# A change to a kernel

A Trainium2 kernel in raw Bass. Each change is traced through the code before it is run; then its result is given, and at the end why.

## The inputs

From the reference program:

~~~python
D_MODEL = 1024
BATCH = 1
SEQ = 256
DEPTH = 1
CHUNK = 64
EPS = 1e-6
N_BRANCH = 2
CONV_DIM = D_MODEL
CONV_WIDTH = 3
SSM_EXPAND = 2
D_SSM = SSM_EXPAND * D_MODEL
SSM_HEAD_DIM = 64
SSM_HEADS = D_SSM // SSM_HEAD_DIM
SSM_GROUPS = 8
SSM_STATE = 128
SSM_CONV_WIDTH = 4
SSM_CONV_DIM = D_SSM + 2 * SSM_GROUPS * SSM_STATE
DT_MIN = 1e-3
DT_MAX = 1e-1
D_FF = 4 * D_MODEL
N_MOD = 6
HEAD_DIM = 64
FOX_HEADS = 8
DIFF_HEADS = 4
FOX_WIDTH = FOX_HEADS * HEAD_DIM
DIFF_WIDTH = DIFF_HEADS * 2 * HEAD_DIM
MIX_WIDTH = FOX_WIDTH + DIFF_WIDTH
IN_WIDTH = 3 * FOX_WIDTH + FOX_HEADS + 3 * DIFF_WIDTH
D_FF_2 = ((8 * D_MODEL // 3 + 255) // 256) * 256
BLOCK_Q = 128
_drawn_inputs = setup_inputs
def setup_inputs(seed=0):
    out = dict(first_inputs(seed))
    for name, value in second_inputs(seed + 1).items():
        if name != "x":
            out[name + "_2"] = value
    return out
def setup_inputs(seed=0):
    import zlib
    import numpy as np
    out = dict(_drawn_inputs(seed))
    spreads = {}
    factors = {'ssm_conv_b': 8.0,
     'd_skip': 7.037,
     'ssm_norm_w': 3.275,
     'ln1_g_2': 8.0,
     'ln2_g_2': 8.0,
     'b_f_2': 8.0,
     'fox_qk_g_2': 8.0,
     'diff_qk_g_2': 8.0,
     'diff_lam_2': 3.197,
     'diff_norm_g_2': 26.428}
    for name, (base, spread) in spreads.items():
        noise = np.random.default_rng([zlib.crc32(name.encode()), seed]).standard_normal(out[name].shape)
        drawn = base * np.exp(spread * noise) if base else spread * noise
        out[name] = __import__('jax').numpy.asarray(drawn.astype(out[name].dtype))
    for name, factor in factors.items():
        out[name] = (out[name] * factor).astype(out[name].dtype)
    return out
~~~

## The kernel

This version passes the check below. Parts that the changes do not touch are left out, as marked.

~~~python
from contextlib import ExitStack
import numpy as np
import concourse.bass as bass
from concourse import mybir
F32 = mybir.dt.float32
F32R = mybir.dt.float32r
I32 = mybir.dt.int32
ALU = mybir.AluOpType
ACT = mybir.ActivationFunctionType
AX_X = mybir.AxisListType.X
P = 128
T = 256
# ... lines 13 to 15 left out
KB = D // P
# ... lines 17 to 27 left out
NRAW, NHL, NACC, NF = 3, 3, 3, 4
# ... lines 29 to 32 left out
NAT = 2
# ... lines 34 to 45 left out
def plan():
# ... lines 47 to 82 left out
    for j in range(4):
        add("o2", j, "w_out_2", 0, D, j * CW, CW, MX)
# ... lines 85 to 98 left out
    for n, s in enumerate(steps):
        if s.kind in ("xbc", "up", "dq", "o2", "gt") and s.j == 0:
# ... lines 101 to 105 left out
    for n, s in enumerate(steps):
# ... lines 107 to 110 left out
        for nb in range(NB):
# ... lines 112 to 119 left out
        if s.group == 2:
            spare[n + 1] = [None, {"dq": "M2", "o2": "M3"}.get(s.kind, "M0")]
# ... lines 122 to 135 left out
    at = 0
    for name in ("ln1", "ln2", "b_ada", "b_ada_2"):
        v = w[name].reshape(-1, P)
        rows[0, at:at + len(v)] = v
        at += len(v)
    at = 0
    for name in ("conv_w", "ssm_norm_w", "final_norm", "ln1_g_2", "ln2_g_2", "ssm_conv_b"):
        v = w[name].reshape(-1, P)
        rows[1, at:at + len(v)] = v
        at += len(v)
    for name in ("fox_qk_g_2", "diff_qk_g_2"):
        v = w[name][0]
        rows[1, at:at + 2, 0:HD] = v
        rows[1, at:at + 2, HD:P] = v
        at += 2
    rows[1, at:at + 1] = w["diff_norm_g_2"]
    rows[2] = w["ssm_conv_w"].reshape(P, P)
    cols = rows.transpose(2, 0, 1).reshape(P, 3 * P)
    vec = np.concatenate([w[name].reshape(-1) for name in ("dt_bias", "a_log", "d_skip", "b_f_2", "diff_lam_2")])
    return np.concatenate([cols, np.broadcast_to(vec, (P, N_VEC))], axis=1)
def build(nc, a, out):
    steps = plan()
    NS = len(steps)
    first = {}
    for n, s in enumerate(steps):
        first.setdefault((s.kind, s.j, s.k), n)
    start_of = {}
    for n, s in enumerate(steps):
        start_of.setdefault(s.kind, n)
    QK_ORDER = [(s.kind, s.j) for s in steps if s.kind in ("dq", "dk", "fq", "fk")]
# ... lines 166 to 171 stand in the diff
    G0, D0 = start_of["gt"], start_of["d2"]
    UP_QUIET = range(start_of["wo"] + 1, U0 + 3)
    col_step = [n for n in range(C0, C0 + C2COL - 7) for _ in range(1 + (n in DOUBLE))]
    assert len(col_step) == C2COL
    col_step += [n for n in range(C0 + C2COL - 7 + C2_GAP, I0 - 2) if n not in UP_QUIET for _ in range(1 + (n in DOUBLE))]
    col_step += [G0 + 3 + k for k in range(NCOL - len(col_step))]
    col_at = {}
    for m, n in enumerate(col_step):
        col_at.setdefault(n, []).append(m)
    C2_AT = col_step[C2COL]
    FG_COLS = sum(n < start_of["fg"] for n in col_step)
    def col_ready(c):
        return col_step[c - NB * NA0 - 1] + 2
    MOD1_AT = col_ready(40)
    MOD2_AT, MOD3_AT, MOD4_AT = W0, col_ready(64), col_ready(88)
    assert MOD1_AT < start_of["wo"] and MOD3_AT < W0 and MOD4_AT < start_of["o2"] and col_step[-1] + 2 < D0
    LATE = {}
    for k, kind in enumerate(("up", "gt")):
        for m in range(2):
            LATE[start_of[kind] + m] = 2 * k + m
    LATE_NORM = (1, 4)
    SUM_AT = (3, 7)
    GAIN_AT = {1: 1, 2: 2, 4: 3}
    NARROW, N_SETTLE = 32, 6
    N_AHEAD = 5
    SETTLE_AT = {start_of["gs"] + 2: "M4", U0 + 6: "M1", G0 + 5: "M1"}
    S_AT = {8: 0, 10: 1, 12: 2, 14: 3, 16: 4, 18: 5, 20: 6, 22: 7}
    T_AT = {11: 0, 13: 1, 15: 2, 17: 3, 19: 4, 20: 5, 21: 6, 22: 7, 23: 8, 24: 9, 25: 10, 26: 11}
    PV_AT = {20: (0,), 21: (1,), 22: (2,), 23: (3,), 25: (4, 5), 26: (6, 7), 27: (8, 9), 28: (10, 11)}
    FG = start_of["fg"]
# ... lines 202 to 213 left out
    with ExitStack() as ctx, ExitStack() as programs:
# ... lines 215 to 222 left out
        S = Sems()
        raw = sb("raw", [P, NRAW, KB, CW])
# ... lines 225 to 347 left out
        def dest(i):
            for base, hi, lo, n0 in ((HID2, hidh, hidl, 0), (U4, uh, ul, 0), (MX, mxh, mxl, None), (U3, uh, ul, 0),
                                     (HID, hidh, hidl, 0), (U2, uh, ul, 0), (MG, ych, ycl, 0), (YS, ysh, ysl, 0),
                                     (YC, ych, ycl, 0), (U1, uh, ul, 0)):
                if i >= base:
# ... lines 353 to 355 left out
                    return hi[:, b, :], lo[:, b, :]
# ... lines 357 to 359 left out
        def rank(n):
            return n - (n > FG)
        def step_at(r):
            return r + (r >= FG)
        def weights(n):
            if n == FG:
                return fg_hi[:, :, :], fg_lo[:, :, :]
            return (w[:, rank(n) % NHL, 0:steps[n].kts, 0:steps[n].cols] for w in (w_hi, w_lo))
        def raw_of(n):
            if n == 0:
                return first_w[:, :, :]
            if n == FG:
                return fg_raw[:, :, :]
            return raw[:, (rank(n) - 1) % NRAW, 0:steps[n].kts, 0:steps[n].cols]
        def raw_name(n):
            if n == FG:
                return "fg_in"
            return f"raw_in{(rank(n) - 1) % NRAW}" if n else "first_in"
        def wait_raw(eng, n):
            eng.wait_ge(S(raw_name(n)), 16 * ((rank(n) - 1) // NRAW + 1) if n and n != FG else 16)
        N_FIRST = 7
        N_CONST = 29
        def drained(s, nb):
            i = NB * s.j + nb
            if s.kind in ("dq", "dk", "fq", "fk"):
                return "qk_raw", NB * QK_ORDER.index((s.kind, s.j)) + nb + 1
            return {
# ... lines 387 to 389 left out
                "wo": ("x_ready", i + 1), "dn": ("x_ready", KB + i + 1), "o2": ("x_ready", 3 * KB + i + 1),
# ... lines 391 to 416 left out
        def split_late(n):
            return I0 <= n < start_of["o2"]
        def adds_tokens(n):
            return steps[n].kind in ("wo", "o2") and steps[n].j > 0
# ... lines 421 to 431 left out
                eng.wait_ge(S("acc_ready"), steps[n].g + NB)
            else:
                eng.wait_ge(S("part_done"), unfinished[n + 1])
        block = programs.enter_context(nc.Block())
        @block.sync
        def _(sp):
            sp.dma_start(cact[:, :], a["c_rows"][0:1, :].to_broadcast([P, D])).then_inc(S("c_in"), 16)
            sp.dma_start(par_all[:, :], a["params"]).then_inc(S("par_in"), 16)
            sp.dma_start(xT[:, :, :], a["x"].rearrange("p (k t) -> p k t", t=T)).then_inc(S("x_in"), 16)
            for item in stream:
                kind, n = item
                if kind == "c2":
                    sp.wait_ge(S("col_sum"), C2COL)
                    sp.dma_start(cact[:, :], a["c_rows"][1:2, :].to_broadcast([P, D])).then_inc(S("c2_in"), 16)
                    continue
                if kind == "col":
                    if n >= 2:
                        sp.wait_ge(S("col_sum"), n - 1)
                    sp.dma_start(colw[:, n % 2, :], a["ada_cols"][n]).then_inc(S(f"col_in{n % 2}"), 16)
                    continue
                if kind == "ada":
                    sp.dma_start(ada_w[:, n, :, :], a["ada_tiles"][n].rearrange("p (b k) -> p b k", k=D))\
                      .then_inc(S(f"ada_in{n}"), 16)
                    continue
                if kind == "dt":
                    sp.wait_ge(S("ada_sum"), NB * 7)
                    sp.dma_start(dt_raw[:, :, :], a["dt_w"].rearrange("p (k c) -> p k c", c=HEADS)).then_inc(S("dt_in"), 16)
                    continue
                if n == FG:
# ... lines 461 to 466 stand in the diff
                src = a["tiles"][s.tile] if s.full else a[f"rest{s.tile}"]
                sp.dma_start(raw_of(n), src.rearrange("p (k c) -> p k c", c=s.cols)).then_inc(S(raw_name(n)), 16)
            for b in range(KB):
                sp.wait_ge(S("x_ready"), 4 * KB + b + 1)
                sp.dma_start(out[:, b * T:(b + 1) * T], xT[:, b, :]).then_inc(S("out_done"), 16)
            sp.wait_ge(S("out_done"), 16 * KB)
        @block.gpsimd
        def _(pool):
            pool.memset(ident[:, :], 0.0).then_inc(S("pc"), 1)
            pool.memset(ones[:, :], 1.0).then_inc(S("pc"), 1)
            pool.memset(blk64[:, :], 0.0).then_inc(S("pc"), 1)
            pool.memset(tri[:, :], 1.0).then_inc(S("pc"), 1)
            pool.memset(mask_st[:, :], 0.0).then_inc(S("pc"), 1)
            pool.memset(mask_ts[:, :], 0.0).then_inc(S("pc"), 1)
            pool.memset(eps[:, 0:1], EPS).then_inc(S("pc"), 1)
            pool.memset(stg[:, :, 0:3], 0.0).then_inc(S("pc"), 1)
            distf = ex[:, 0, :]
            disti = ex[:, 1, :].bitcast(I32)
            pool.iota(disti[:, 0:P], pattern=[[1, P]], base=0, channel_multiplier=-1).then_inc(S("pc"), 1)
            pool.iota(disti[:, P:3 * P], pattern=[[1, T]], base=-P, channel_multiplier=-1).then_inc(S("pc"), 1)
            pool.wait_ge(S("pc"), 10)
            pool.affine_select(out=ident[:, :], in_=ident[:, :], compare_op=ALU.not_equal, fill=1.0, base=0,
                               pattern=[[-1, P]], channel_multiplier=1).then_inc(S("pc"), 1)
            for i, o in enumerate((0, HD)):
                pool.wait_ge(S("pc"), 11 + i)
                pool.memset(blk64[o:o + HD, o:o + HD], 1.0).then_inc(S("pc"), 1)
            pool.wait_ge(S("pc"), 13)
            pool.affine_select(out=tri[:, :], in_=tri[:, :], compare_op=ALU.is_ge, fill=0.0, base=0,
                               pattern=[[1, T]], channel_multiplier=-1).then_inc(S("pc"), 1)
# ... lines 496 to 525 left out
                            pool.wait_ge(S("xsum_done"), SUMS[{2: 1, 4: 2}[n]])
                    else:
                        first = rt[:, x, :]
                        pool.wait_ge(S("sq_added"), added_at(n, b - 1, x) + 1)
                    pool.tensor_tensor(rt[:, x, :], first, sq[:, k % 4, :], ALU.add).then_inc(S("sq_added"), 1)
            def lo_part(i):
                hi, lo = dest(i)
                pool.wait_ge(S("act_hi"), i + 1)
                pool.tensor_tensor(lo, uf[:, i, :] if i < YC else fr[:, i % NF, :], hi.bitcast(F32), ALU.subtract).then_inc(S("act_lo"), 1)
            def attn_slot(at):
                for c in PV_AT.get(at - 2, ()):
                    if c < 4:
                        lo_part(MX + c)
                for c in PV_AT.get(at, ()):
                    if c >= 4 and c % 2:
                        lo_part(MX + 4 + (c - 4) // 2)
            def gx_lo(norm, b):
                k = LATE_NORM.index(norm)
                c = k * KB + b
                pool.wait_ge(S("gx_hi"), c + 1)
                if b == 0:
                    pool.wait_ge(S("sh_hi"), k + 1)
                    pool.tensor_tensor(gxl[:, :, T:NX], SH[norm].unsqueeze(2).to_broadcast([P, KB, 2]),
                                       gxh[:, :, T:NX].bitcast(F32), ALU.subtract)
                pool.tensor_tensor(gxl[:, b, 0:T], cct[:, b % 2, :], gxh[:, b, 0:T].bitcast(F32), ALU.subtract)\
                    .then_inc(S("gx_lo"), 1)
            pool.wait_ge(S("xroot"), 1)
            pool.wait_ge(S("ada_sum"), NB)
            for b in range(KB):
                pool.tensor_tensor(uf[:, b, :], xT[:, b, :], rt[:, 0, :], ALU.mult).then_inc(S("f_ready"), 1)
# ... lines 556 to 563 stand in the diff
                    if s.kind == "cb":
                        lo_part(YC + NB * s.j + nb)
                    q = NB * (n - SCAN0) + nb
                    if 0 <= q < HEADS:
# ... lines 568 to 573 stand in the diff
                    pool.wait_ge(S("zsq"), NB * zs)
                    pool.tensor_tensor(sq[:, k, :], sq[:, k, :], sq[:, k + 1, :], ALU.add).then_inc(S("zpair"), 1)
                if 0 <= zs < 8:
                    for nb in range(NB):
                        b = NB * zs + nb
                        pool.wait_ge(S("sz_done"), b + 1)
                        pool.wait_ge(S("yadd_done"), b + 1)
                        pool.tensor_tensor(xs[:, b, :], xs[:, b, :], gt[:, nb, :], ALU.mult).then_inc(S("yz_done"), 1)
                for b in z_blocks(zs):
                    lo_part(YS + b)
                if s.kind == "so" and s.last:
                    for nb in range(NB):
                        lo_part(MG + NB * s.j + nb)
                for kind, norm in (("wo", 1), ("dn", 2), ("o2", 4)):
                    if s.kind == kind and s.last:
                        for nb in range(NB):
                            if 1 <= NB * s.j + nb < KB - 1:
                                add_squares(norm, NB * s.j + nb)
                            if norm in LATE_NORM:
                                gx_lo(norm, NB * s.j + nb)
                if s.kind == "up" and s.j == 0:
                    for i in range(U2, HID):
                        lo_part(i)
                if s.kind == "up":
                    for nb in range(NB):
                        lo_part(HID + NB * s.j + nb)
                if s.kind == "dq" and s.j == 0:
                    for i in range(U3, MX):
# ... lines 602 to 607 stand in the diff
                    for at in last_slots:
                        attn_slot(at)
                if s.kind == "gt" and s.j == 0:
                    for i in range(U4, HID2):
                        lo_part(i)
                if s.kind == "u2":
                    for nb in range(NB):
                        lo_part(HID2 + NB * s.j + nb)
        @block.scalar
        def _(act):
            def split_hi(n):
                wait_raw(act, n)
                if n != FG and n - NHL >= NAT:
                    wait_step(act, step_at(rank(n) - NHL))
                hi, _ = weights(n)
                act.activation(hi, raw_of(n), ACT.Copy)\
                   .then_inc(S("hi_ready"), 1)
            def hi_part(i, shift=None):
                hi, _ = dest(i)
                x = fr[:, i % NF, :]
                act.wait_ge(S("f_ready"), i + 1)
                if shift is None:
                    act.activation(hi, x, ACT.Copy).then_inc(S("act_hi"), 1)
                else:
                    act.activation(hi, x, ACT.Identity, bias=shift)
                    act.activation(x, x, ACT.Identity, bias=shift).then_inc(S("act_hi"), 1)
            def x_square(n, b):
                if n == 0:
                    act.wait_ge(S("x_in"), 16)
# ... lines 637 to 662 left out
            def gx_hi(norm, b):
                k = LATE_NORM.index(norm)
# ... lines 665 to 674 left out
            def x_norm(n):
                x_root(n)
                u = NORM_U[3 if n == 2 else n]
                for b in range(KB):
                    if b == N_AHEAD and n != 2:
                        split_hi({1: U0, 4: G0}[n] + NHL)
# ... lines 681 to 704 left out
            for b in range(KB):
                if b == KB - 1:
                    split_hi(2)
# ... lines 708 to 710 left out
                hi, _ = dest(U1 + b)
                act.activation(hi, uf[:, b, :], ACT.Identity, bias=SH[0][:, b:b + 1], scale=gain[:, 0, b:b + 1])
# ... lines 713 to 755 left out
            for n in range(NS):
                s = steps[n]
                if 3 <= n < NS - 2 and not split_late(n) and n not in LATE:
                    split_hi(n + 2)
# ... lines 760 to 762 left out
                if n == D_LAST - 1 or (s.kind, s.j) in (("wo", 2), ("o2", 2)) and s.last:
# ... lines 764 to 775 left out
                for nb in range(NB):
# ... lines 777 to 826 left out
                    if s.kind in ("dq", "dk", "fq", "fk"):
                        b = {"dq": 0, "dk": 4, "fq": 8, "fk": 12}[s.kind] + NB * s.j + nb
                        if nb == 0 and QK_ORDER.index((s.kind, s.j)):
                            act.wait_ge(S("qsum_done"), QK_ORDER.index((s.kind, s.j)))
# ... lines 831 to 842 left out
                    if X0 <= n and NB * (n - X0) + nb - 1 in range(32):
                        i = NB * (n - X0) + nb - 1
# ... lines 845 to 847 left out
                        act.activation(dst, cv[:, i % 2, :], ACT.Silu).then_inc(S("silu_done"), 1)
                    if takes and pending:
                        hi_part(pending.pop())
                    base = {"cb": YC, "so": MG, "up": HID, "u2": HID2}.get(s.kind)
                    if base is not None and s.last:
                        pending.append(base + NB * s.j + nb)
                    for kind, norm in (("wo", 1), ("dn", 2), ("o2", 4)):
                        if s.kind == kind and s.last:
                            x_square(norm, NB * s.j + nb)
                            if norm in LATE_NORM:
                                gx_hi(norm, NB * s.j + nb)
                    q = NB * (n - SCAN0) + nb
                    if 0 <= q < HEADS:
                        if q % 4 == 0:
                            g = q // 4
                            act.wait_ge(S("scores"), g + 1)
                            if g == 0:
                                act.wait_ge(S("pc"), N_CONST)
                            if g >= 2:
                                act.wait_ge(S("mul_done"), 4 * (g - 1))
                            act.activation(sc[:, g % 2, :], M3[:, 0:3 * P], ACT.Copy).then_inc(S("sc_done"), 1)
                        if q == 0:
                            act.wait_ge(S("nac_done"), 1)
                        act.wait_ge(S("bc_done"), q + 1)
                        if q >= 4:
                            act.wait_ge(S("y_done"), q - 3)
                        bank = (M1, M2)[q % 2]
                        act.activation(EXS[q % 4][:, 0:T], bank[:, 0:T], ACT.Exp, bias=nac[:, 0, q:q + 1])
                        act.activation(EXS[q % 4][:, T:T + P], bank[:, T:T + P], ACT.Exp, bias=nac[:, 1, q:q + 1])\
# ... lines 877 to 884 stand in the diff
                        split_hi(n + 3)
                    if n == 4 and nb == 0:
                        act.wait_ge(S("dt_mm"), 1)
                        act.activation(gt[0:HEADS, 0, :], M0[0:HEADS, 0:T], ACT.Copy).then_inc(S("dt_t"), 1)
                    if n == FG + 1 and nb == 0:
                        act.wait_ge(S("acc_ready"), steps[FG].g + NB)
                        act.activation(cv[0:8, 0, :], BANK[steps[FG].banks[0]][0:8, 0:T], ACT.Copy).then_inc(S("fg_t"), 1)
                    if n == FG + 3 and nb == 1:
# ... lines 893 to 899 stand in the diff
                    log1p_exp_parts(dtr[:, 1:6, :], dtr[:, 0, :], 0)
                if n == FG + 2:
                    log1p_exp_parts(fgr[:, 1:6, :], fgr[:, 0, :], 1)
                if zs in (5, 9):
                    log_exp_table()
                    act.wait_ge(S("zsum_done"), zs - 1)
                    for bank, _ in Z_BANK[0:2] if zs == 5 else Z_BANK[2:4]:
                        inverse_root(bank[:, :], bank[:, :], 2 * P, "zroot")
                for b in z_blocks(zs):
                    hi_part(YS + b)
                if split_ahead(n):
                    split_hi(n + 3)
                if s.kind == "wo" and s.j == 3:
                    x_norm(1)
                if s.kind == "dn" and s.j == 3 and s.last:
                    x_norm(2)
                    split_hi(FG)
                    split_hi(FG + 1)
                if s.kind == "fv" and s.j == 1:
                    for at in last_slots:
                        attn_slot(at)
                if s.kind == "o2" and s.j == 3:
                    x_norm(4)
        @block.tensor
        def _(pe):
            free = {}
            def take(bank):
                if bank in free:
                    pe.wait_ge(S(free[bank][0]), free[bank][1])
# ... lines 929 to 952 left out
                else:
                    last = sq[:, square_at(n, KB - 1) % 4, :]
                    pe.wait_ge(S("sq_added"), added_at(n, KB - 2) + 1)
                    pe.matmul(M4[:, 0:T], ones[:, :], rt[:, 0, :], start=True, stop=False)
                    pe.wait_ge(S("xsq"), square_at(n, KB - 1) + 1)
                    pe.matmul(M4[:, 0:T], ones[:, :], last, start=False, stop=True).then_inc(S("xsum_done"), 1)
                free["M4"] = ("xroot", ROOT[n] + (n == 2))
                if n == 2:
                    free["M3"] = ("xroot", ROOT[n])
            def keep_busy(count):
                for _ in range(count):
                    pe.matmul(M1[:, 0:T], ones[:, :], tri[:, :], start=True, stop=True)
            x_sum(0)
            pe.wait_ge(S("pc"), N_CONST)
            keep_busy(16)
            def first_part(n, nb, i):
                out_ = BANK[steps[n].banks[nb]][:, 0:T]
                if i == 0:
                    take(steps[n].banks[nb])
                    free[steps[n].banks[nb]] = drained(steps[n], nb)
                    if nb == 0:
                        wait_raw(pe, n)
                pe.wait_ge(S("act_hi"), i + 1)
                ins = pe.matmul(out_, raw_of(n)[:, i, nb * P:(nb + 1) * P], uf[:, i, :], start=(i == 0), stop=(i == KB - 1))
                if i == KB - 1:
                    ins.then_inc(S("acc_ready"), 1)
            def product_part(n, nb, i):
                s = steps[n]
                H, L = operands(s.act)
# ... lines 982 to 987 stand in the diff
                kt = (4, 5, 6, 7, 0, 1, 2, 3)[i] if s.act == MX else i
                need = s.act + s.kt0 + i + 1
                if n in LATE:
                    pe.wait_ge(S("gx_lo"), LATE[n] // 2 * KB + i + 1)
                elif need > seen[0]:
                    pe.wait_ge(S("act_lo"), need)
                    seen[0] = need
                x_hi, x_lo = (gxh[:, i, :], gxl[:, i, :]) if n in LATE else (H[:, s.kt0 + kt, :], L[:, s.kt0 + kt, :])
                wh, wl = (w[:, kt, :] for w in weights(n))
                if s.tokens_out:
                    o = out_[:, 0:s.cols]
                    x_hi, x_lo = x_hi[:, nb * P:(nb + 1) * P], x_lo[:, nb * P:(nb + 1) * P]
                    pairs = ((x_hi, wh), (x_hi, wl), (x_lo, wh))
                else:
                    o = out_[:, 0:NX if n in LATE else T]
                    if s.kind == "fg":
                        o = out_[0:8, 0:T]
                    else:
                        wh, wl = wh[:, nb * P:(nb + 1) * P], wl[:, nb * P:(nb + 1) * P]
                    pairs = ((wh, x_hi), (wh, x_lo), (wl, x_hi))
                for j, (l, r) in enumerate(pairs):
                    ins = pe.matmul(o, l, r, start=(s.k == 0 and i == 0 and not j),
                                    stop=(s.last and i == s.kts - 1 and j == 2))
                if i == s.kts - 1 or (s.kind == "fg" and i == 3):
                    if s.last:
                        ins.then_inc(S("acc_ready"), 1)
                    elif nb == NB - 1:
                        ins.then_inc(S("part_done"), 1)
            def settle(n):
                name = SETTLE_AT[n]
                take(name)
                for _ in range(N_SETTLE):
                    pe.matmul(BANK[name][0:NARROW, 0:T], w_hi[:, rank(n) % NHL, 0, 0:NARROW], uh[:, 0, :], start=True, stop=True)
            def products(n, nb):
# ... lines 1022 to 1036 left out
                if size > 1 and nb == 0:
# ... lines 1038 to 1049 left out
                    order = [(m, b, i) for i in range(KB) for m in range(n + NAT * (size == 3), n + size) for b in range(NB)]
# ... lines 1051 to 1099 left out
            def attn_slot(at):
                if at in S_AT:
# ... lines 1102 to 1107 left out
                    if fox:
                        pe.wait_ge(S("fcum_done"), 2)
                        pe.wait_ge(S("fcum_zero"), 1)
# ... lines 1111 to 1136 left out
                    pe.wait_ge(S("v_out"), NB * (c // 2 + 1 if c < 4 else 2 + c // 4))
                    for t, (o, n_) in enumerate(((0, T), (P, P))):
                        for c in group:
                            lo_, m, r = (512 + c * P, P, 0) if c < 4 else ((c - 4) * HD, HD, HD * (c % 2))
                            ins = pe.matmul(BANK[name][r:r + m, o:T], v[:, t, lo_:lo_ + m], pt[:, c, t * T:t * T + n_],
                                            start=(t == 0), stop=(t == 1))
                            if t:
                                ins.then_inc(S("pv_done"), 1)
                    free[name] = ("o_copied", c + 1) if c < 4 else ("f_ready", MX + 4 + (c - 4) // 2 + 1)
                for c in PV_AT.get(at - 1, ()):
                    if c < 4:
                        pe.wait_ge(S("osq"), c + 1)
                        take("M0")
                        pe.matmul(M0[:, 0:T], ones[:, :], sq[:, 0, :], start=True, stop=True).then_inc(S("osum"), 1)
                        free["M0"] = ("oroot", c + 1)
            def z_sum(g):
                bank, name = Z_BANK[g // 2]
                if g % 2 == 0:
                    take(name)
                if g in (0, 2):
                    pe.wait_ge(S("exp_done"), HEADS)
                pe.wait_ge(S("zpair"), g + 1)
                pe.matmul(bank[:, g % 2 * T:(g % 2 + 1) * T], ones[:, :], sq[:, 2 * ((g + 1) % 2), :], start=True, stop=True)\
                  .then_inc(S("zsum_done"), 1)
                free[name] = ("f_ready", YS + 4 * (g // 2 + 1))
            jq = 0
            for n in range(NS):
                s = steps[n]
                for nb in range(NB):
# ... lines 1166 to 1172 stand in the diff
                            o = M3[:, t * HEADS:(t + 1) * HEADS]
                            if t:
                                pe.matmul(o, ones[:, :], dta[:, 0, 0:HEADS], start=True, stop=False)
                            pe.matmul(o, tri[:, 0:P], dta[:, t, 0:HEADS], start=(t == 0), stop=True)
                        pe.matmul(M3[0:2 * HEADS, T:2 * T], dta[:, 0, :], tri[:, :], start=True, stop=False)
                        pe.matmul(M3[0:2 * HEADS, T + P:2 * T], dta[:, 1, :], tri[:, 0:P], start=False, stop=True)\
                          .then_inc(S("ac_done"), 1)
                        free["M3"] = ("cum_done", 1)
                    zs = n - Z0
                    slot = NB * (n - X0) + nb
                    if 18 <= slot < 34:
                        x_transpose(slot - 18)
                    if 0 <= NB * (n - SCAN0) + nb < HEADS + 2:
                        scan_slot(NB * (n - SCAN0) + nb)
                    if nb == 0 and n and steps[n - 1].kind in ("dq", "dk", "fq", "fk"):
                        jq += 1
                        name, bank = Q_BANK(jq)
                        take(name)
                        pe.wait_ge(S("qsq"), NB * jq)
                        pe.matmul(bank[:, :], blk64[:, :], sq[:, 2:4, :].rearrange("p a b -> p (a b)"), start=True, stop=True)\
                          .then_inc(S("qsum_done"), 1)
                        free[name] = ("qsum_read", jq)
                    if split_late(n):
                        attn_slot(NB * (n - I0) + nb)
                    if n == 3 and nb == 1:
                        pe.wait_ge(S("dt_lo"), 1)
                        take("M0")
                        for i in range(KB):
                            for j, (w, x) in enumerate(((dt_hi, uh), (dt_hi, ul), (dt_lo, uh))):
# ... lines 1202 to 1211 left out
                    if n == FG + 2 and nb == 0:
                        pe.wait_ge(S("fg_t"), 1)
                        for t in range(TT):
                            ins = pe.transpose(BANK[steps[FG].banks[0]][:, T + t * 8:T + (t + 1) * 8],
                                               cv[0:8, 0, t * P:(t + 1) * P], ident[0:8, 0:8])
                        ins.then_inc(S("fg_tr"), 1)
                    if n == FG + 3 and nb == 1:
                        pe.wait_ge(S("nlf_done"), 1)
                        take("M4")
                        for t in range(TT):
                            o = M4[:, t * 8:(t + 1) * 8]
                            if t:
                                pe.matmul(o, ones[:, :], dta[:, 0, 0:8], start=True, stop=False)
                            pe.matmul(o, tri[:, 0:P], dta[:, t, 0:8], start=(t == 0), stop=True)
                        pe.matmul(M4[0:2 * HEADS, T:2 * T], dta[:, 0, :], tri[:, :], start=True, stop=False)
                        pe.matmul(M4[0:2 * HEADS, T + P:2 * T], dta[:, 1, :], tri[:, 0:P], start=False, stop=True)\
                          .then_inc(S("fc_done"), 1)
                        free["M4"] = ("fcum_done", 2)
                if s.kind == "dn" and s.j == 3 and s.last:
                    x_sum_ahead()
                    x_sum(2)
                    keep_busy(7)
                if s.kind == "fv" and s.j == 1:
                    for at in last_slots:
                        attn_slot(at)
        @block.vector
        def _(dve):
            chain = [0]
            def link(ins):
                chain[0] += 1
                ins.then_inc(S("dve_chain"), 1)
                dve.wait_ge(S("dve_chain"), chain[0])
# ... lines 1244 to 1250 stand in the diff
                return fr[:, i % NF, :]
            def make_gain(n):
                ins = dve.scalar_tensor_tensor(gain[:, n, :], SCL[n], 1.0, LN[n], ALU.add, ALU.mult)
                if n == 3:
                    link(ins)
                    ins = dve.tensor_tensor(gain[:, 3, :], gain[:, 3, :], final_w, ALU.mult)
                ins.then_inc(S("gains"), 1)
            def x_norm(n, b0, b1):
                if b0 == 0:
                    dve.wait_ge(S("xroot"), ROOT[n])
                    dve.wait_ge(S("gains"), GAIN_AT[n])
                m = 3 if n == 2 else n
                for b in range(b0, b1):
                    i = NORM_U[m] + b
                    f = f_slot(i)
                    ins = dve.scalar_tensor_tensor(f, xT[:, b, :], gain[:, m, b:b + 1], mx[:, 0:T], ALU.mult, ALU.mult)
                    if b % 2:
                        link(ins)
                        ins = dve.tensor_scalar(f, f, SH[m][:, b:b + 1], None, ALU.add)
                    ins.then_inc(S("f_ready"), 1)
            def final_norm():
                dve.wait_ge(S("xroot"), ROOT[2] + 1)
                for b in range(KB):
                    dve.scalar_tensor_tensor(xT[:, b, :], xT[:, b, :], final_w[:, b:b + 1], sq[:, 0, :], ALU.mult,
                                             ALU.mult).then_inc(S("x_ready"), 1)
            def softplus(w, z, k, sign):
                dve.wait_ge(S("sp_e"), k + 1)
                link(dve.tensor_scalar(w[:, 2, :], w[:, 1, :], 1.0, None, ALU.add))
                dve.tensor_scalar(w[:, 4, :], w[:, 2, :], -1.0, None, ALU.add).then_inc(S("sp_w"), 1)
                dve.wait_ge(S("sp_w"), k + 1)
                link(dve.tensor_tensor(w[:, 4, :], w[:, 1, :], w[:, 4, :], ALU.subtract))
# ... lines 1282 to 1313 left out
            link(dve.tensor_tensor(small[:, 1:2], small[:, 5:6], small[:, 4:5], ALU.subtract))
# ... lines 1315 to 1378 left out
            for n in range(NS):
                s = steps[n]
                if n + 2 < NS and not split_late(n) and s.kind != "xbc" and not adds_tokens(n) and n not in LATE and n not in (D_LAST, U0 + 2):
# ... lines 1382 to 1393 left out
                if s.kind == "o2" and s.j == 0:
# ... lines 1395 to 1397 left out
                for nb in range(NB):
# ... lines 1399 to 1418 left out
                    if n == FG + 2 and nb == 0:
                        dve.wait_ge(S("fg_tr"), 1)
                        dve.tensor_tensor(fgr[:, 0, :].rearrange("p (t h) -> p t h", h=8),
                                          BANK[steps[FG].banks[0]][:, T:T + 16].rearrange("p (t h) -> p t h", h=8),
                                          bf.unsqueeze(1).to_broadcast([P, TT, 8]), ALU.add).then_inc(S("fg_z"), 1)
                    if s.kind == "xbc":
# ... lines 1425 to 1435 left out
                        if nb == 1 and n == 1:
                            dve.wait_ge(S("dt_hi"), 1)
                            dve.tensor_tensor(dt_lo[:, :, :], dt_raw[:, :, :], dt_hi[:, :, :].bitcast(F32), ALU.subtract)\
# ... lines 1439 to 1447 left out
                    slot = NB * (n - X0) + nb
# ... lines 1449 to 1486 left out
                    for kind, gate in (("wo", 0), ("dn", 1), ("o2", 2), ("d2", 3)):
# ... lines 1488 to 1511 left out
                            late_f(i, nb)
                    q = NB * (n - SCAN0) + nb
                    if 0 <= q < HEADS + 2:
                        yadd_slot(q)
                    prev = steps[n - 1] if n else None
                    if nb == 1 and prev and prev.kind in ("dq", "dk", "fq", "fk"):
                        jq += 1
                        dve.wait_ge(S("qroot"), jq)
                        ins = dve.scalar_tensor_tensor(qt, Q_BANK(jq)[1][:, :], HD * EPS, qr, ALU.add, ALU.mult)
                        ins.then_inc(S("qsum_read"), 1)
                        dve.wait_ge(S("qsum_read"), jq)
                        link(dve.scalar_tensor_tensor(qt, qt, -0.5 / HD, qr, ALU.mult, ALU.mult))
                        link(dve.scalar_tensor_tensor(qr, qt, 1.5, qr, ALU.add, ALU.mult))
                        base, gcol = {"dq": (0, small[:, 7:8]), "dk": (4, qk_gain[:, 3:4]), "fq": (8, small[:, 6:7]),
                                      "fk": (12, qk_gain[:, 1:2])}[prev.kind]
                        for half in range(NB):
                            b = base + NB * prev.j + half
                            dve.scalar_tensor_tensor(qk[:, b, :], qk[:, b, :], gcol, rt[:, half, :], ALU.mult, ALU.mult)\
                               .then_inc(S("qk_done"), 1)
                    if split_late(n):
                        attn_slot(NB * (n - I0) + nb)
                    if n == FG + 3 and nb == 1:
                        dve.wait_ge(S("fcum_hi"), 1)
                        dve.tensor_scalar(fcum[:, :, :].rearrange("p a b -> p (a b)"), M4[:, 0:16], -1.0, None, ALU.mult)\
                           .then_inc(S("fcum_done"), 1)
                        low = fcum_t[HEADS:2 * HEADS, P:3 * P]
                        link(dve.tensor_tensor(low, M4[HEADS:2 * HEADS, T:2 * T], low.bitcast(F32), ALU.subtract))
                        dve.tensor_copy(fcum_t[0:2 * HEADS, 0:P], fcum_t[0:2 * HEADS, P:2 * P].bitcast(F32))\
                           .then_inc(S("fcum_done"), 1)
                    if split_late(n) and n > FG and nb == LO_NB:
# ... lines 1542 to 1548 stand in the diff
                        low = cum_t[HEADS:2 * HEADS, 0:T]
                        link(dve.tensor_tensor(low, M3[HEADS:2 * HEADS, T:2 * T], low.bitcast(F32), ALU.subtract))
                        dve.tensor_copy(cum_t[0:2 * HEADS, T:3 * P], cum_t[0:2 * HEADS, P:T].bitcast(F32)).then_inc(S("cum_done"), 1)
                if n == SOFT_AT:
                    softplus(dtr[:, 1:6, :], dtr[:, 0, :], 0, 1.0)
                    flat = lambda t_: t_[:, :, :].rearrange("p a b -> p (a b)")
                    link(dve.tensor_copy(flat(dt_sb), dtr[:, 5, :]))
                    for t in range(TT):
                        ins = dve.tensor_tensor(dta[:, t, :].rearrange("p (a h) -> p a h", h=HEADS),
                                                dt_sb[:, t, :].unsqueeze(1).to_broadcast([P, 2, HEADS]),
                                                nega[:, :].unsqueeze(1).to_broadcast([P, 2, HEADS]), ALU.mult)
                    ins.then_inc(S("dta_done"), 1)
                if n == FG + 2:
                    softplus(fgr[:, 1:6, :], fgr[:, 0, :], 1, -1.0)
                    link(dve.memset(dta[:, :, :], 0.0))
                    for o in (0, HEADS):
                        ins = dve.tensor_copy(dta[:, :, o:o + 8], fgr[:, 5, :].rearrange("p (t h) -> p t h", h=8))
                    ins.then_inc(S("nlf_done"), 1)
                zs = n - Z0
                for b in z_blocks(zs):
                    g = b // NB
                    dve.wait_ge(S("zroot"), g // 2 + 1)
                    dve.scalar_tensor_tensor(f_slot(YS + b), xs[:, b, :], norm_w[:, b:b + 1],
                                             Z_BANK[g // 2][0][:, g % 2 * T:(g % 2 + 1) * T], ALU.mult,
                                             ALU.mult).then_inc(S("f_ready"), 1)
                if adds_tokens(n):
                    split_lo(n + 2)
                if split_ahead(n):
                    split_lo(n + 3)
                if s.kind == "wo" and s.j == 3:
                    x_norm(1, 0, N_AHEAD)
                if s.kind == "dn" and s.j == 3 and s.last:
                    x_norm(2, 0, KB)
                    final_norm()
                    split_lo(FG)
                    split_lo(FG + 1)
# ... lines 1585 to 1587 left out
                if s.kind == "o2" and s.j == 3:
# ... lines 1589 to 1627 left out
~~~

## The check

Each version is built for the chip and then run in the instruction-level simulator with its race detector on. The run must end, and the outputs must be finite and agree with the reference within bounds. A version can fail by a data race, a semaphore race, a deadlock, NaN or inf, wrong values, a read of memory that it has not written, or a refusal by the build. The simulator fills memory that was never written with NaN and refuses most reads of bytes that still belong to an earlier tile.

## Change 1, to the kernel above

~~~diff
--- before.py
+++ after.py
@@ -166,6 +166,8 @@
     X0, C0, Z0, I0 = (start_of[k] for k in ("xbc", "cc", "z", "dq"))
     SCAN0 = C0 + 1
     SOFT_AT = X0 + 5
+    CUM_AT = SOFT_AT + 3
+    TAIL_KT, TAILS = 5, [*range(X0 + 4, X0 + 18), *range(I0 + 4, start_of["o2"])]
     NCOL = 12 * KB - NB * NA0
     C2COL = 48 - NB * NA0
     U0, W0 = start_of["up"], start_of["dn"]
@@ -461,6 +463,8 @@
                     sp.wait_ge(S("col_sum"), FG_COLS)
                 elif n - NRAW >= NAT:
                     sp.wait_ge(S("lo_ready"), step_at(rank(n) - NRAW) - NAT + 1)
+                    if step_at(rank(n) - NRAW) in TAILS:
+                        sp.wait_ge(S("lo_tail"), TAILS.index(step_at(rank(n) - NRAW)) + 1)
                 elif n - NRAW >= 1:
                     sp.wait_ge(S("acc_ready"), steps[n - NRAW].g + NB)
                 s = steps[n]
@@ -556,8 +560,14 @@
                 if b:
                     lo_part(U1 + b - 1)
             lo_part(U1 + KB - 1)
+            def split_tail(n):
+                pool.wait_ge(S("lo_ready"), n - NAT + 1)
+                hi, lo = (w[:, TAIL_KT:KB, :] for w in weights(n))
+                pool.tensor_tensor(lo, raw_of(n)[:, TAIL_KT:KB, :], hi.bitcast(F32), ALU.subtract).then_inc(S("lo_tail"), 1)
             for n in range(NS):
                 s = steps[n]
+                if n + 2 in TAILS and not split_late(n):
+                    split_tail(n + 2)
                 for nb in range(NB):
                     if split_late(n):
                         attn_slot(NB * (n - I0) + nb)
@@ -568,6 +578,10 @@
                         pool.wait_ge(S("exp_done"), q + 1)
                         pool.wait_ge(S("sc_done"), q // 4 + 1)
                         pool.tensor_tensor(EXS[q % 4], EXS[q % 4], sc[:, q // 4 % 2, :], ALU.mult).then_inc(S("mul_done"), 1)
+                if n == FG + 3:
+                    pool.wait_ge(S("fcum_zero"), 1)
+                if n + 2 in TAILS and split_late(n):
+                    split_tail(n + 2)
                 zs = n - Z0
                 if 1 <= zs < 9:
                     k = 2 * (zs % 2)
@@ -602,6 +616,7 @@
                         lo_part(i)
                 if n == FG + 2:
                     pool.wait_ge(S("nlf_done"), 1)
+                    pool.wait_ge(S("lo_tail"), TAILS.index(n + 2) + 1)
                     pool.tensor_copy(fcum_t[2 * HEADS:P, :], ident[2 * HEADS:P, 0:1].to_broadcast([P - 2 * HEADS, 3 * P]))\
                         .then_inc(S("fcum_zero"), 1)
                 if s.kind == "fv" and s.j == 1:
@@ -877,8 +892,8 @@
                            .then_inc(S("exp_done"), 1)
                     if split_late(n):
                         attn_slot(NB * (n - I0) + nb)
-                    if n == I0 + 1:
-                        split_hi(n + 3 + nb)
+                    if n in (I0 + 1, FG) and nb == 1:
+                        split_hi(n + 3)
                     if split_late(n) and split_late(n + 1) and n > FG and nb == 1:
                         split_hi(n + 3)
                     if n < 2 and nb == 0:
@@ -893,7 +908,7 @@
                         act.wait_ge(S("fc_done"), 1)
                         act.activation(fcum_t[0:2 * HEADS, P:3 * P], M4[0:2 * HEADS, T:2 * T], ACT.Copy)\
                            .then_inc(S("fcum_hi"), 1)
-                    if n == SOFT_AT + 2 and nb == 0:
+                    if n == CUM_AT and nb == 0:
                         act.wait_ge(S("ac_done"), 1)
                         act.activation(cum_t[0:2 * HEADS, 0:T], M3[0:2 * HEADS, T:2 * T], ACT.Copy).then_inc(S("cum_hi"), 1)
                 if n == SOFT_AT:
@@ -982,6 +997,8 @@
                 out_ = BANK[s.banks[nb]]
                 if nb == 0 and i == 0:
                     pe.wait_ge(S("lo_ready"), n - NAT + 1)
+                if n in TAILS and nb == 0 and i == TAIL_KT:
+                    pe.wait_ge(S("lo_tail"), TAILS.index(n) + 1)
                 if s.k == 0 and i == 0:
                     take(s.banks[nb])
                     free[s.banks[nb]] = drained(s, nb) if n not in LATE else ("late_ready", NB * LATE[n] + nb + 1)
@@ -1166,7 +1183,7 @@
                     products(n, nb)
                     if nb == 1 and 2 <= n - Z0 < 10:
                         z_sum(n - Z0 - 2)
-                    if n == SOFT_AT + 2 and nb == 0:
+                    if n == CUM_AT and nb == 0:
                         pe.wait_ge(S("dta_done"), 1)
                         take("M3")
                         for t in range(TT):
@@ -1244,7 +1261,10 @@
             def split_lo(n):
                 dve.wait_ge(S("hi_ready"), n - NAT + 1)
                 hi, lo = weights(n)
-                dve.tensor_tensor(lo, raw_of(n), hi.bitcast(F32), ALU.subtract).then_inc(S("lo_ready"), 1)
+                raw_ = raw_of(n)
+                if n in TAILS:
+                    hi, lo, raw_ = (w[:, 0:TAIL_KT, :] for w in (hi, lo, raw_))
+                dve.tensor_tensor(lo, raw_, hi.bitcast(F32), ALU.subtract).then_inc(S("lo_ready"), 1)
             def f_slot(i):
                 if i >= NF:
                     dve.wait_ge(S("act_lo"), i - NF + 1)
@@ -1542,7 +1562,7 @@
                         split_lo(n + 2)
                     if n == I0 + 1 and nb == LO_NB:
                         split_lo(n + 3)
-                    if n == SOFT_AT + 2 and nb == 0:
+                    if n == CUM_AT and nb == 0:
                         dve.wait_ge(S("cum_hi"), 1)
                         dve.tensor_scalar(nac[:, :, :].rearrange("p a b -> p (a b)"), M3[:, 0:TT * HEADS], -1.0, None,
                                           ALU.mult).then_inc(S("nac_done"), 1)
~~~

### Trace

1. The hunks in order.
- Constants: CUM_AT = SOFT_AT + 3, TAIL_KT = 5, TAILS = steps X0+4..X0+17 and I0+4 up to o2.
- sync: an extra wait on `lo_tail` before a `raw` slot is refilled.
- gpsimd: `split_tail(n)` writes k-tiles 5..7 of `w_lo` from `raw` and `w_hi`. It is called at the head of early steps and after the nb loop of late steps.
- gpsimd: a `fcum_zero` wait at FG+3.
- gpsimd: a `lo_tail` wait before the `fcum_t` copy at FG+2.
- scalar: `split_hi(I0+4)` moves from nb 0 to nb 1, and `split_hi(I0+5)` moves to step FG.
- scalar, tensor, vector: the cumulative block (M3, `cum_t`, `nac`) moves from SOFT_AT+2 to CUM_AT.
- tensor: `lo_tail` wait at nb 0, i == 5.
- vector: `split_lo` covers only k-tiles 0..4 for tail steps.

2. Positions. `if s.kind == "xbc"` contains `n == 1`, and the first group skips NAT steps, so X0 = 0 and the first tails are 4..17. Step I0 is the first dq step. Widths of 512 give two steps each for dq, dk, dv, fq, fk, fv, plus fg: 13 steps. The scalar change also fixes FG: `split_hi(FG)` and `split_hi(FG+1)` run after dn, then came I0+4 and I0+5, so FG = I0+2. The second range is then I0+4..I0+12, nine steps, and FG is in neither range.

3. Is the whole `w_lo` tile still written? `split_lo` takes `w[:, 0:TAIL_KT, :]` and `split_tail` takes `w[:, TAIL_KT:KB, :]`: 0..4 and 5..7, eight tiles with no gap. These steps contract over D, so `kts` should be 8; the plan lines are left out, but the kinds named (xbc, dq, dk, fq, fk, fv) all read a normed D-wide input.

4. Does each tail get exactly one call? Early: gpsimd steps n = 2..15 give tails 4..17, 14 increments. Late: n = I0+2..I0+10, all `split_late`, give I0+4..I0+12, increments 15..23. I0+4 - 2 = FG is already late, so none falls between the two branches. `TAILS.index(n) + 1` matches this order. The single producer is the Pool queue; each core takes the instructions in order, so full completions follow in order.

5. Does PE read a tail tile before its wait? The wait is at i == 5, nb 0, while `kt = (4,5,6,7,0,1,2,3)[i]` applies for `s.act == MX`. There kt 5 would be read at i = 1. Only o2 uses MX (`add("o2", ..., MX)`), and the range stops before o2, so kt = i in every tail step. The nb 1 products either follow nb 0, or in the grouped order `for i ... for m ... for b` have b = 0 ahead of b = 1 at the same i. Closed.

6. Are Pool's reads of `raw` and `w_hi`, and its write to `w_lo`, ordered? For n = 4, Pool waits `lo_ready >= 3`; DVE incremented it after `hi_ready >= 3`; ACT incremented that after `wait_raw`. For n = 7, slot 7 % 3 = 1 was step 4's. ACT's `split_hi(7)` waits for step 4 to finish on PE, so Pool's write follows PE's last read transitively. In the other direction, the next tenant of the slot waits for PE's step, and PE itself waited on `lo_tail`. That also covers full-width `split_lo` calls after a tail step, such as 20 over 17.

7. Can a DMA overwrite `raw` while Pool still reads it? Load 7 uses slot 6 % 3 = 0, as step 4 did (3 % 3 = 0). SP now waits `lo_ready` for 4 and `lo_tail >= 1`. Load 20 waits on tail 17, value 14. Late: load I0+7 has rank I0+6, minus 3 is I0+3, and `step_at` gives I0+4, value 15. That is the true previous tenant across the FG offset. Load I0+5 replaces I0+1, not a tail. Closed by the two added SP lines.

8. Can the early waits form a cycle? PE step 4 needs Pool step 2, which needs `split_lo(4)`. Before it, past its constants, Pool has only the U1 products, which wait for `xroot` and `ada_sum`, and the U1 low parts, which wait for `act_hi`; ACT's `split_hi(4)` also comes after its U1 loop. In a middle trip, n = 9: Pool waits for DVE's split of 11, needed by PE at 11. Load 12 waits for tail 9, made at Pool step 7. Any `cb` low part at Pool step n waits for an ACT part fed by DVE at n and drained about one slot later, before PE needs tail n+3. At n = 15, tail 17 is issued. Scan work starts at C0+1, and xbc alone takes 4096/256 = 16 steps, so scan work does not precede that tail if cc follows xbc. The cc placement is in left-out plan lines.

9. Late waits. Pool at FG does slots 4 and 5, then tail I0+4, whose low head DVE makes at I0+1. PE needs it at I0+4. At I0+10, Pool has passed slots up to 21. Its attention `lo_part` calls begin at slot 22 (`PV_AT.get(at - 2)` with 20), in step I0+11. So no tail stands behind one. Load I0+7 for ACT at I0+4 needs the tail from Pool step I0+2. No cycle.

10. FG+2 and FG+3. Pool at FG+2 issues tail FG+4, waits `nlf_done`, then waits for `lo_tail` index(FG+4)+1 = 17: its own already issued instruction, so that wait ends. `nlf_done` comes at the end of DVE step FG+2. ACT at FG+2 nb 1 runs `split_hi(FG+5)`, whose load needs tail FG+2, issued by Pool at FG. At FG+3, Pool waits for its own `fcum_zero` increment, already issued. PE needs it only for fox scores. Closed.

11. ACT order of halves. Before: I0+4, I0+5 at step I0+1, then I0+6 at FG+1. Now: I0+4 at I0+1, I0+5 at FG, I0+6 at FG+1. The sequence is unchanged and `hi_ready` counts stay aligned. DVE splits I0+4 at I0+1 and I0+5 at FG+1, after ACT's FG. One open point: LO_NB is left out. If it is 0, DVE at I0+1 nb 0 waits for ACT's nb 1. Cycle? ACT would need something DVE makes in nb 1 first. The printed late waits at I0+1 (`qsum_done` 1) come from PE; lines 831 to 842 are left out. No printed line closes a cycle.

12. CUM_AT = 8. PE, ACT and DVE all move together at nb 0. `dta_done` comes at the end of step 5. PE still does `take("M3")` and sets `free["M3"]`. The next printed consumers, `nac_done` and the scan slots, start at SCAN0; `x_transpose` starts at slot 18, which is step 9, after this block in PE order. `dta` is rewritten only at FG+2. Closed as far as printed.

13. Legality. Pool `tensor_tensor` with SBUF inputs and a `hi.bitcast(F32)` input has the same form as `lo_part`. No operand is in PSUM, which the Trainium skill's PSUM page forbids to GpSimd. The same skill's GPSIMD page warns that consecutive Pool instructions are not a barrier across cores. `split_tail` reads only ACT and DMA data and its waits cover both. No memory is added; one semaphore is.

14. Weighing. No fault follows from the printed lines. The riskiest access is Pool's read of `raw` k-tiles 5..7 against the refill by DMA, closed by `sp.wait_ge(S("lo_tail"), TAILS.index(step_at(rank(n) - NRAW)) + 1)`. The residual risk is a wait cycle through LO_NB or left-out M3 users. The forecast is a pass.

Verdict before the run: it passes the check (chance of passing: 86 in 100).

### Result

The version passed the check. It also gave the right result on a Trainium2 chip.

## Why change 1 passed

A near version failed with a data race:

~~~text
RaceCondition: Serialization hazard (Pool instruction with Q7 core 0 reading SBUF partitions 64-79 then Pool instruction with Q7 core 4 reading SBUF partitions 64-79): the earlier instruction is Pool instruction #231 and engine Pool is only synchronized with Pool instructions through #230 when the current instruction issues; two Q7 cores both reading, or both writing, the same 16 SBUF partitions at the same time can corrupt data and hang the Pool engine (seen on trn2 hardware). Make the Pool engine wait for the earlier instruction's completion before it issues the current one.
Earlier instruction:
[cut]
~~~

From that version to this one:

~~~diff
--- before.py
+++ after.py
@@ -579,4 +579,6 @@
                         pool.wait_ge(S("sc_done"), q // 4 + 1)
                         pool.tensor_tensor(EXS[q % 4], EXS[q % 4], sc[:, q // 4 % 2, :], ALU.mult).then_inc(S("mul_done"), 1)
+                if n == FG + 3:
+                    pool.wait_ge(S("fcum_zero"), 1)
                 if n + 2 in TAILS and split_late(n):
                     split_tail(n + 2)
~~~

The easiest place to break is around the Pool copy of `fcum_t[2 * HEADS:P, :]` at FG+2. With HEADS = 32 (`SSM_HEADS`, and the message's partition 64), it reads `ident` from partition 64, so Q7 core 0 serves partitions 64-79. `split_tail` starts at partition 0, so core 4 serves 64-79. The rule, from the message, is that two Q7 cores may not both read, or both write, the same 16 partitions unless Pool waits for the earlier instruction to complete.

The change puts a `split_tail` on each side. Before the copy stands `pool.wait_ge(S("lo_tail"), TAILS.index(n + 2) + 1)`. After it, `split_tail(FG + 5)` is the next Pool compute instruction, since slots 10 and 11 give no `lo_part`; `pool.wait_ge(S("fcum_zero"), 1)` at FG+3 orders it.

The near version lacks only that second wait. Its message has core 0 reading 64-79, then core 4 reading 64-79, with Pool synchronized only through #230. The one added line waits only for the copy's `fcum_zero` and removes the fault, so #231 is the copy, and the later instruction is the next one Pool issues, `split_tail(FG + 5)`.

In the kernel before the change the copy's next Pool compute was `lo_part(MX)`, which waits on `act_hi`. That likely comes after fox scores whose PE work waited for `fcum_zero`.

The trace in hindsight. The forecast was right, but the decisive hazard was never examined. Step 10 met both new waits around the copy and tested only whether they end, adding "PE needs it only for fox scores. Closed." The remark is true of PE, but "Closed" did not follow from it: Pool's own next instruction reads the same partitions through another core, and the `fcum_zero` wait at FG+3 serves Pool. Step 14 then named the `raw` refill as the riskiest access and left this pair out. Step 13 cited the cross-core warning but checked only who produced the data, not the start partitions 64 and 0.

The recounted values 1, 14, 15 and 17 for `lo_tail` hold. The simulator pass removes the wait-cycle doubts of steps 11 and 12 for the simulator, and the chip run gave the right result. Steps 3, 8, 11 and 12 rested partly on left-out lines.

To carry over. When a change adds Pool instructions next to one whose operand starts at another partition, map each Q7 core from each operand's start and check that Pool waits for completion in both directions, even when no data passes between them.
